# A change to a kernel

A Trainium2 kernel in Tile. Each change is traced through the code before it is run; then its result is given, and at the end why.

## The inputs

From the reference program:

~~~python
D_MODEL = 1024
BATCH = 1
SEQ = 512
DEPTH = 4
N_MIXERS = 4
EPS = 1e-6
CONV_WIDTH = 1024
CONV_K = 3
FOX_HEADS = 8
FOX_HEAD_DIM = 128
FOX_WIDTH = FOX_HEADS * FOX_HEAD_DIM
Q_BLOCK = 128
GDN_HEADS = 8
GDN_HEAD_DIM = 128
GDN_WIDTH = GDN_HEADS * GDN_HEAD_DIM
GDN_CONV_K = 4
GDN_CHUNK = 64
SWA_HEADS = 16
SWA_KV_HEADS = 4
SWA_GROUP = SWA_HEADS // SWA_KV_HEADS
SWA_HEAD_DIM = 64
SWA_WIDTH = SWA_HEADS * SWA_HEAD_DIM
SWA_KV_WIDTH = SWA_KV_HEADS * SWA_HEAD_DIM
WINDOW = 128
ROPE_THETA = 10000.0
N_CONV_LAYERS = (DEPTH + 3) // 4
N_FOX_LAYERS = (DEPTH + 2) // 4
N_GDN_LAYERS = (DEPTH + 1) // 4
N_SWA_LAYERS = DEPTH // 4
DEPTH_2 = 1
N_MEM = 256
SB_HEADS = 8
SB_HEAD_DIM = 64
SB_WIDTH = SB_HEADS * SB_HEAD_DIM
ML_HEADS = 4
ML_HEAD_DIM = 128
ML_WIDTH = ML_HEADS * ML_HEAD_DIM
ML_CONV = 4
ML_CHUNK = 128
XA_HEADS = 4
XA_HEAD_DIM = 128
XA_WIDTH = XA_HEADS * XA_HEAD_DIM
N_BRANCH = 3
D_FF = 2816
FF_CONV = 3
IN_TOTAL = sum(IN_SIZES)
_drawn_inputs = setup_inputs
def setup_inputs(seed=0):
    out = dict(first_inputs(seed))
    for name, value in second_inputs(seed + 1).items():
        if name != "x":
            out[name + "_2"] = value
    return out
def setup_inputs(seed=0):
    import zlib
    import numpy as np
    out = dict(_drawn_inputs(seed))
    spreads = {}
    factors = {'swa_sinks': 8.0,
     'g_mix_2': 4.313,
     'ml_conv_b_2': 64.0,
     'ml_b_i_2': 200.0,
     'ml_g_out_2': 34.358,
     'g_mem_2': 8.0,
     'xa_g_q_2': 8.0,
     'xa_g_k_2': 8.0,
     'g_ffn_2': 13.55,
     'ff_conv_b_2': 27.482}
    for name, (base, spread) in spreads.items():
        noise = np.random.default_rng([zlib.crc32(name.encode()), seed]).standard_normal(out[name].shape)
        drawn = base * np.exp(spread * noise) if base else spread * noise
        out[name] = __import__('jax').numpy.asarray(drawn.astype(out[name].dtype))
    for name, factor in factors.items():
        out[name] = (out[name] * factor).astype(out[name].dtype)
    return out
~~~

## The kernel

This version passes the check below. Parts that the changes do not touch are left out, as marked.

~~~python
import math
from collections import OrderedDict
from contextlib import ExitStack, contextmanager
import numpy as np
import concourse.bass as bass
from concourse import mybir
F32 = mybir.dt.float32
F32R = mybir.dt.float32r
BF16 = mybir.dt.bfloat16
I32 = mybir.dt.int32
AF = mybir.ActivationFunctionType
ALU = mybir.AluOpType
AX = mybir.AxisListType
PSUM = bass.MemoryType.PSUM
DRAM = bass.MemoryType.DRAM
P = 128
S = 512
D = 1024
NK = 8
NT = 4
EPS = 1e-6
NEG = -1e30
NW = 3
# ... lines 24 to 43 left out
def pack(inp):
# ... lines 45 to 73 left out
    blk = lambda at, n: fm_units(w[:, at:at + n], range(n // P))
    alt = lambda a, b: np.stack([a, b], axis=1).reshape(-1, P, 1024)
    gates = blk(4104, 3072)
# ... lines 77 to 122 left out
    off, parts, n = {}, [], 0
    for k, v in cols.items():
        off[k] = (n, v.shape[1])
        n += v.shape[1]
        parts.append(v)
# ... lines 128 to 130 left out
    inv = 10000.0 ** (-np.arange(32) / 32.0)
    cons = {
        "c": OrderedDict(
            ident=np.eye(P),
            ones=np.ones((P, P)),
            freq=np.tile(inv, (P, 1)),
        ),
        "c1": OrderedDict(caus=np.where(i[:, None] >= i[None, :], 0.0, NEG)),
        "c2": OrderedDict(
            half=(i[:, None] % 32 // 16) == (np.arange(32)[None, :] // 16),
            e16=(i[:, None] % 16) == np.arange(16)[None, :],
            strict=np.where(i[:, None] > i[None, :], 0.0, NEG),
            causT=np.where(i[:, None] <= i[None, :], 0.0, NEG),
        ),
        "c3": OrderedDict(band=np.where((rel >= 0) & (rel < P), 0.0, NEG)),
        "c4": OrderedDict(
            causT=np.where(i[:, None] <= i[None, :], 0.0, NEG),
            stri01=i[:, None] < i[None, :],
            striT=np.where(i[:, None] < i[None, :], 0.0, NEG),
            ntri=np.where(i[:, None] >= i[None, :], -1.0, 0.0),
        ),
# ... lines 152 to 160 stand in the diff
        n = 0
        for k, v in d.items():
            coff[k] = (grp, n, v.shape[1])
            n += v.shape[1]
        out[grp] = np.concatenate([np.asarray(v, np.float32) for v in d.values()], axis=1)
    out = OrderedDict((k, np.ascontiguousarray(v)) for k, v in out.items())
    return out, off, coff
class Stream:
    def __init__(self, kb, look=NW - 1):
        self.kb, self.look = kb, look
        self.plan, self.ready, self.pos, self.done = [], [], 0, 0
        self.slot, self.unit = 0, None
    def add(self, src, n, base=0):
        for i in range(n):
            self.plan.append(src if n == 1 else src[base + i])
    def fetch(self):
        kb, nc = self.kb, self.kb.nc
        i = self.done
        self.done += 1
        n = self.plan[i].shape[-1]
        raw = kb.wp.tile([P, 1024], F32, tag="raw", name=f"raw{i}", bufs=3)[:, :n]
        nc.sync.dma_start(raw, self.plan[i])
        hi = kb.wp.tile([P, 1024], F32R, tag="whi", name=f"whi{i}", bufs=NW)[:, :n]
        lo = kb.wp.tile([P, 1024], F32R, tag="wlo", name=f"wlo{i}", bufs=NW)[:, :n]
# ... lines 185 to 190 stand in the diff
        c = slice(self.slot % 8 * P, (self.slot % 8 + 1) * P)
        self.slot += 1
        return self.unit[0][:, c], self.unit[1][:, c]
    def next(self):
        while self.done < min(self.pos + 1 + self.look, len(self.plan)):
            self.fetch()
        r = self.ready[self.pos]
        self.ready[self.pos] = None
# ... lines 199 to 227 stand in the diff
        self.off, self.coff = off, coff
        pool = lambda *a, **k: ctx.enter_context(tc.tile_pool(*a, **k))
        self.cp = pool(name="cp", bufs=1)
        self.wp = pool(name="wp", bufs=4)
        self.ap = pool(name="ap", bufs=1)
        self.gs = pool(name="gs", bufs=2)
        self.pj = pool(name="pj", bufs=3, space=PSUM)
        self.uid = 0
        self.lp = self.sp = self.pa = self.stage = None
        self.stage = ("pa", 4)
        nc = self.nc
        a = aps["cols"]
        self.cols = self.cp.tile([P, a.shape[1]], F32, name="cols")
        nc.scalar.dma_start(self.cols, a)
        self.cons = {}
        self.load_cons("c", self.cp)
        self.ident = self.con("ident")
        self.ones = self.con("ones")
        self.nhalf = self.cp.tile([P, 16], F32, name="nhalf")
        nc.gpsimd.memset(self.nhalf, -0.5)
        self.W = Stream(self)
        self.dp = pool(name="dp", bufs=1, space=DRAM)
        self.identb = self.cp.tile([P, P], BF16, name="identb")
        nc.vector.tensor_copy(self.identb, self.ident)
    def load_cons(self, grp, pool):
        a = self.aps[grp]
        t = pool.tile([P, -(-a.shape[1] // 16) * 16], F32, name=f"cons_{grp}")[:, :a.shape[1]]
        self.nc.gpsimd.dma_start(t, a)
        self.cons[grp] = t
    def col(self, key, j=None):
        o, n = self.off[key]
        return self.cols[:, o:o + n] if j is None else self.cols[:, o + j:o + j + 1]
    def con(self, key):
        grp, o, n = self.coff[key]
        return self.cons[grp][:, o:o + n]
    def n(self, s):
        self.uid += 1
        return f"{s}{self.uid}"
    @contextmanager
    def scope(self, cons=None, banks=5):
        old = self.lp, self.sp, self.pa, self.stage
        with ExitStack() as c:
            self.stage = ("pa", banks)
            if banks:
                self.pa = c.enter_context(self.tc.tile_pool(name=self.n("pa"), bufs=banks, space=PSUM))
# ... lines 273 to 277 left out
        self.lp, self.sp, self.pa, self.stage = old
    def big(self, name, dt=F32, bufs=2, shape=None):
        shape = list(shape or [P, S])
        if len(shape) > 2 or shape[1] % 16 == 0:
            return self.lp.tile(shape, dt, tag=name, name=self.n(name), bufs=bufs)
        n = shape[1]
        return self.lp.tile([shape[0], -(-n // 16) * 16], dt, tag=name, name=self.n(name), bufs=bufs)[:, :n]
    def glob(self, name, dt=F32, bufs=1):
        return self.ap.tile([P, S], dt, tag=name, name=self.n(name), bufs=bufs)
    def small(self, shape, name, bufs=4, dt=F32):
        return self.sp.tile(shape, dt, tag=name, name=self.n(name), bufs=bufs)
    def acc(self, name="pj"):
        return self.pj.tile([P, S], F32, tag="pj", name=self.n(name))
    def att(self, name="pa"):
        tag, bufs = self.stage
        return self.pa.tile([P, S], F32, tag=tag, name=self.n(name), bufs=bufs)
    def mm3(self, out, a, b, start, stop):
        nc = self.nc
        (ah, al), (bh, bl) = a, b
        nc.tensor.matmul(out, ah, bh, start=start, stop=False)
        nc.tensor.matmul(out, ah, bl, start=False, stop=False)
        self.last = nc.tensor.matmul(out, al, bh, start=False, stop=stop)
    def split(self, src, name, scale=None, bufs=8, new=None):
        nc = self.nc
        new = new or self.big
        hi = new(name + "h", F32R, bufs)
        lo = new(name + "l", F32R, bufs)
# ... lines 305 to 312 left out
        wh, wl = self.W.next()
        ps = self.acc()
# ... lines 315 to 319 left out
        ps = self.acc()
# ... lines 321 to 324 left out
        ps = [self.acc() for _ in range(min(nt, 3))]
# ... lines 326 to 337 left out
        self.h, self.sq = [], None
# ... lines 339 to 350 left out
    def rstd_col(self, sq, n, scale=None, nt=NT):
        nc = self.nc
        ps = self.att("ms")
        for t in range(nt):
            nc.tensor.matmul(ps[:, t:t + 1], sq[:, t * P:(t + 1) * P], self.ones[:, 0:1], start=True, stop=True)
        m = self.gs.tile([P, NT], F32, tag="ms", name=self.n("ms"))
        if scale is None:
            nc.vector.tensor_scalar(m[:, :nt], ps[:, :nt], 1.0 / n, EPS, ALU.mult, ALU.add)
        else:
            nc.vector.tensor_mul(m, ps[:, :nt], scale)
            nc.vector.tensor_mul(m, m, scale)
            nc.vector.tensor_scalar(m, m, 1.0 / n, EPS, ALU.mult, ALU.add)
        rc = self.gs.tile([P, 16], F32, tag="rcol", name=self.n("rcol"), bufs=3)[:, :NT]
        nc.gpsimd.tensor_tensor(rc[:, :nt], m[:, :nt], self.nhalf[:, :nt], ALU.pow)
        return rc
    def col_bcast(self, rc, name):
        nc = self.nc
        dg = self.glob("sq")
        for t in range(NT):
            nc.vector.tensor_scalar_mul(dg[:, t * P:(t + 1) * P], self.ident, rc[:, t:t + 1])
        ps = self.att("bc")
        nc.tensor.matmul(ps, self.ones, dg, start=True, stop=True)
        b = self.glob(name)
        nc.scalar.copy(b, ps)
        return b
    def norm_end(self):
        self.rc = self.rstd_col(self.sq, D)
        self.rb = self.col_bcast(self.rc, "rb")
    def silu_z(self, bufs=3):
# ... lines 380 to 385 left out
    def silu_z_tanh(self, bufs=3):
# ... lines 387 to 394 left out
    def gate(self, y, z, col=None):
        nc = self.nc
        gg = self.big("gg", bufs=1)
        if col is None:
            nc.vector.tensor_mul(gg, y, z)
        else:
            nc.vector.scalar_tensor_tensor(gg, y, col, z, ALU.mult, ALU.mult)
        return self.split(gg, "g")
# ... lines 403 to 406 left out
    def out_proj(self, g, gain, scale=None):
# ... lines 408 to 430 left out
        rb = self.rb
        r2 = self.big("r2", bufs=1)
        nc.vector.tensor_mul(r2, rb, rb)
        us = [self.big(f"u{i}", bufs=1, shape=[P, S + 2]) for i in range(2)]
# ... lines 435 to 457 left out
        def get(r, bufs=2):
            b = self.big(name, bufs=bufs)
            nc.sync.dma_start(b, d[r:r + 1, :].to_broadcast([P, S]))
            return b
        return get
    def small_fm(self, n, h):
        hi, lo = self.W.next()
        ps = self.acc()
# ... lines 466 to 469 left out
    def fox_layer(self):
        nc = self.nc
        self.norm_end()
        h, rb, rc = self.h, self.rb, self.rc
        H = 8
# ... lines 475 to 495 left out
        for hd in range(H):
# ... lines 497 to 502 left out
            bias = ncb(hd)
# ... lines 504 to 535 left out
            ops = self.att("o")
# ... lines 537 to 551 left out
    def conv_taps(self, u, key, j, n, name="y", bias=None, bufs=2):
        nc = self.nc
        y = self.big(name, bufs=bufs)
        if bias is None:
            nc.vector.tensor_scalar_mul(y, u[:, 0:S], self.col(f"{key}0", j))
        else:
            nc.vector.tensor_scalar(y, u[:, 0:S], self.col(f"{key}0", j), bias, ALU.mult, ALU.add)
        for t in range(1, n):
            nc.vector.scalar_tensor_tensor(y, u[:, t:t + S], self.col(f"{key}{t}", j), y, ALU.mult, ALU.add)
        return y
    def t4(self, src, name, dst=None):
        ps = self.att(name)
        for t in range(NT):
            c = slice(t * P, (t + 1) * P)
            self.nc.tensor.transpose(ps[:, c], src[:, c], self.ident)
        return ps
    def sumsq4(self, ps, name, tmp="sqs"):
        nc = self.nc
        s = self.big(tmp, bufs=1)
        nc.scalar.activation(s, ps, AF.Square)
        r = self.small([P, NT], name)
        nc.vector.tensor_reduce(r, s.rearrange("p (t d) -> p t d", t=NT), AX.X, ALU.add)
        return r
    def rsqrt_small(self, r, scale, eps, name, n=NT):
        nc = self.nc
        m = self.small([P, n], name + "m")
        nc.vector.tensor_scalar(m, r, scale, eps, ALU.mult, ALU.add)
        o = self.small([P, n], name)
        nc.gpsimd.tensor_tensor(o, m, self.nhalf[:, :n], ALU.pow)
# ... lines 581 to 587 stand in the diff
        strict = self.con("strict").unsqueeze(1).to_broadcast([P, NT, P])
        causT = self.con("causT").unsqueeze(1).to_broadcast([P, NT, P])
# ... lines 590 to 704 stand in the diff
            for t in range(NT):
                c = blk[t]
# ... lines 707 to 823 stand in the diff
        nc.vector.tensor_add(d2, d1[:, :, 0], d1[:, :, 1])
        dd = self.dp.tile([P, NT * B], F32, name=self.n("dd"), tag="dd", bufs=2)
        nc.sync.dma_start(dd, d2.rearrange("p t b -> p (t b)"))
# ... lines 827 to 836 stand in the diff
            for a in (slice(0, 2), slice(2, 4)):
# ... lines 838 to 877 stand in the diff
                w = NT * s
                for lo, pair in rows:
                    for t in range(NT):
                        c = slice(t * s, (t + 1) * s)
# ... lines 882 to 896 stand in the diff
        nc = self.nc
        with ExitStack() as c:
            tp = c.enter_context(self.tc.tile_pool(name="rope", bufs=1))
            pi = tp.tile([P, NT], I32, name="pos_i")
            nc.gpsimd.dma_start(pi, self.aps["pos"])
# ... lines 902 to 904 left out
            for t in range(NT):
                nc.vector.tensor_scalar_mul(ang[:, t], self.con("freq"), pf[:, t:t + 1])
            c1, c2 = 6.28125, 0.0019350051879882812
            c3 = 2 * math.pi - c1 - c2
            big = 1.5 * 2.0 ** 23
            for name, quarter in (("sin", 0.0), ("cos", 0.25)):
                k = tp.tile([P, NT, 32], F32, name=f"k_{name}")
                r = self.cp.tile([P, NT, 32], F32, name=f"rope_{name}")
                nc.vector.tensor_scalar(k, ang, 1.0 / (2 * math.pi), quarter, ALU.mult, ALU.add)
                nc.vector.tensor_scalar_add(k, k, big)
                nc.vector.tensor_scalar_add(k, k, -big)
                nc.vector.scalar_tensor_tensor(r, k, -c1, ang, ALU.mult, ALU.add)
                nc.vector.scalar_tensor_tensor(r, k, -c2, r, ALU.mult, ALU.add)
                nc.vector.scalar_tensor_tensor(r, k, -c3, r, ALU.mult, ALU.add)
                if quarter:
                    nc.vector.tensor_scalar_add(r, r, math.pi / 2)
# ... lines 921 to 923 left out
    def swa_layer(self):
        nc = self.nc
        self.stage = ("s", 2)
        self.norm_end()
        h, rb, rc = self.h, self.rb, self.rc
        cr, sr = self.small([P, NT, 64], "cr", 1), self.small([P, NT, 64], "sr", 1)
        for t in range(NT):
            col = rc[:, t:t + 1]
# ... lines 932 to 935 left out
        def rope(ps, t, n, outs):
            p3 = ps.rearrange("p (n d) -> p n d", n=n)
            a, b = self.big("ra", F32, 1, [P, n, 64]), self.big("rb", F32, 1, [P, n, 64])
            bc = lambda v: v.unsqueeze(1).to_broadcast([P, n, v.shape[1]])
# ... lines 940 to 945 left out
        ps = self.tm(h)
# ... lines 947 to 953 left out
        kT, qT = [], []
# ... lines 955 to 1055 left out
        nc.scalar.activation(s, x, AF.Square, scale=self.col("nwf", m))
# ... lines 1057 to 1065 left out
        rc = self.gs.tile([P, 16], F32, tag="rcol", name=self.n("rcol"), bufs=3)[:, :NT]
        nc.vector.tensor_mul(rc, r1, r2)
        self.rc = rc
        self.rb = self.col_bcast(rc, "rb")
# ... lines 1070 to 1072 left out
        hi, lo = pool.tile([P, NK, 256], F32R, name="mem_hi"), pool.tile([P, NK, 256], F32R, name="mem_lo")
# ... lines 1074 to 1092 left out
        with self.scope(banks=2):
# ... lines 1094 to 1167 left out
        h, rb, rc = self.h, self.rb, self.rc
        out = []
        H = 4
# ... lines 1171 to 1283 left out
        h, rb, rc = self.h, self.rb, self.rc
# ... lines 1285 to 1388 left out
        us = [self.big(f"u{i}", F32, 1, [P, S + 2]) for i in range(3)]
# ... lines 1390 to 1406 left out
def build(tc, aps, off, coff, layers=range(6)):
    with ExitStack() as ctx:
        kb = KB(ctx, tc, aps, off, coff)
        nc = tc.nc
        W = kb.W
        plan = [[("w0", 0, 40)], [("w1", 0, 4), ("w1f", 0, 1), ("w1", 4, 36)], [("w2f", 0, 1), ("w2", 0, 40)], [("w3", 0, 28)],
                [("w4m", 0, 8), ("w4", 0, 4), ("w4f", 0, 1), ("w4", 4, 28), ("w5", 0, 44)], [("w6", 0, 66)]]
# ... lines 1414 to 1417 left out
        kb.x = [aps["xT"][k] for k in range(NK)]
# ... lines 1419 to 1428 left out
        for i in range(4):
            if i in layers:
                if i == 3:
                    kb.mp = ctx.enter_context(tc.tile_pool(name="mp", bufs=1))
# ... lines 1433 to 1436 left out
        if 4 in layers:
            if 3 not in layers:
                kb.mp = ctx.enter_context(tc.tile_pool(name="mp", bufs=1))
# ... lines 1440 to 1447 left out
def kernel(**inputs):
# ... lines 1449 to 1451 left out
    arrays, off, coff = pack(inputs)
    nc = _bacc.Bacc("TRN2", target_bir_lowering=False, num_devices=1)
    aps = {}
    for k, v in arrays.items():
        aps[k] = nc.dram_tensor(f"in_{k}_dram", v.shape, mybir.dt.from_np(v.dtype), kind="ExternalInput").ap()
    aps["out"] = nc.dram_tensor("out_0_dram", (NK, P, S), F32, kind="ExternalOutput").ap()
# ... lines 1458 to 1462 left out
~~~

## The check

Each version is built for the chip and then run in the instruction-level simulator with its race detector on. The run must end, and the outputs must be finite and agree with the reference within bounds. A version can fail by a data race, a semaphore race, a deadlock, NaN or inf, wrong values, a read of memory that it has not written, or a refusal by the build. The simulator fills memory that was never written with NaN and refuses most reads of bytes that still belong to an earlier tile. Tile gives a tile its slot at its first write; tiles of one tag take their slots in the order in which the code first writes them, while other ready work may be reordered; a deadlock over slots is found when the kernel is built.

## Change 1, to the kernel above

~~~diff
--- before.py
+++ after.py
@@ -152,9 +152,9 @@
     }
     for s in (16, 32, 64):
         a, b = i[:, None] // s, i[None, :] // s
-        cons["c2"].update({
-            f"bd{s}": a == b, f"odd{s}": a % 2 == 1, f"even{s}": a % 2 == 0,
-            f"off{s}": (a == b + 1) & (a % 2 == 1)})
+        cons["c2"].update({f"odd{s}": a % 2 == 1, f"even{s}": a % 2 == 0})
+        if s == 16:
+            cons["c2"].update(bd16=a == b, off16=(a == b + 1) & (a % 2 == 1))
     coff = {}
     cons["c4"] = OrderedDict((k + "4", v) for k, v in cons["c4"].items())
     for grp, d in cons.items():
@@ -185,6 +185,28 @@
         nc.scalar.copy(hi, raw)
         nc.vector.tensor_sub(lo, raw, hi.bitcast(F32))
         self.ready.append((hi, lo))
+    def load(self, i):
+        assert i == self.done
+        self.done += 1
+        n = self.plan[i].shape[-1]
+        raw = self.kb.wp.tile([P, 1024], F32, tag="raw", name=f"raw{i}", bufs=3)[:, :n]
+        self.kb.nc.sync.dma_start(raw, self.plan[i])
+        self.ready.append((raw, None))
+    def upper(self, i):
+        kb, (raw, _) = self.kb, self.ready[i]
+        hi = kb.wp.tile([P, 1024], F32R, tag="whi", name=f"whi{i}", bufs=NW)[:, :raw.shape[1]]
+        kb.nc.scalar.copy(hi, raw)
+        self.ready[i] = raw, hi
+    def lower(self, i):
+        kb, (raw, hi) = self.kb, self.ready[i]
+        lo = kb.wp.tile([P, 1024], F32R, tag="wlo", name=f"wlo{i}", bufs=NW)[:, :raw.shape[1]]
+        kb.nc.vector.tensor_sub(lo, raw, hi.bitcast(F32))
+        self.ready[i] = hi, lo
+    def take(self):
+        r = self.ready[self.pos]
+        self.ready[self.pos] = None
+        self.pos += 1
+        return r
     def tile(self):
         if self.slot % 8 == 0:
             self.unit = self.next()
@@ -199,29 +221,61 @@
         self.pos += 1
         return r
 class Weave:
-    def __init__(self):
-        self.t, self.chains = 0.0, []
-    def begin(self, chain):
-        self.chains.append([self.t, chain])
-        self.step(self.chains[-1])
-    def step(self, c):
-        r = next(c[1], None)
-        if r is None:
+    LATENCY = {"PE": 0.25, "ACT": 0.15, "DVE": 0.12, "POOL": 0.2}
+    def __init__(self, **banks):
+        self.now = 0.0
+        self.free_at = dict.fromkeys(self.LATENCY, 0.0)
+        self.banks = {k: [0.0] * n for k, n in banks.items()}
+        self.at, self.val = {}, {}
+        self.chains = []
+        self.busy = dict.fromkeys(self.LATENCY, 0.0)
+    def begin(self, chain, rank=1, filler=False):
+        c = [self.now, chain, None, rank, filler]
+        self.chains.append(c)
+        self.resume(c)
+    def resume(self, c):
+        self.now = c[0]
+        c[2] = next(c[1], None)
+        if c[2] is None:
             self.chains.remove(c)
-            return
-        self.t += r[0]
-        c[0] = self.t + r[1]
-    def run(self, filler, cost):
-        more = True
-        while more or self.chains:
-            c = min(self.chains, key=lambda c: c[0], default=None)
-            if c and c[0] <= self.t:
-                self.step(c)
-            elif more:
-                more = next(filler, self) is not self
-                self.t += cost if more else 0.0
+    def put(self, key, val=True):
+        self.at[key], self.val[key] = self.now, val
+    def release(self, bank):
+        self.banks[bank].append(self.now)
+    def start(self, c):
+        what = c[2]
+        if what[0] == "until":
+            return max([c[0]] + [self.at.get(k, math.inf) for k in what[1:]])
+        if what[0] == "sleep":
+            return c[0]
+        if what[0] == "take":
+            return max(c[0], min(self.banks[what[1]], default=math.inf))
+        t = max(c[0], self.free_at[what[0]])
+        if len(what) > 2:
+            t = max(t, min(self.banks[what[2]], default=math.inf))
+        return t + 0.35 if c[4] else t
+    def run(self):
+        while self.chains:
+            c = min(self.chains, key=lambda c: (self.start(c) if c[2][0] in ("until", "sleep", "take") else max(self.start(c), self.free_at[c[2][0]]), c[3]))
+            t = self.start(c)
+            assert t < math.inf, [(c[2], c[0]) for c in self.chains]
+            what = c[2]
+            if what[0] == "until":
+                c[0] = t
+            elif what[0] == "sleep":
+                c[0] = t + what[1]
+            elif what[0] == "take":
+                self.banks[what[1]].remove(min(self.banks[what[1]]))
+                c[0] = t
             else:
-                self.t = c[0]
+                t -= 0.35 if c[4] else 0.0
+                if len(what) > 2:
+                    self.banks[what[2]].remove(min(self.banks[what[2]]))
+                end = t + what[1]
+                self.free_at[what[0]] = end
+                self.busy[what[0]] += what[1]
+                c[0] = end + (0.0 if c[4] else self.LATENCY[what[0]])
+            self.resume(c)
 class KB:
     def __init__(self, ctx, tc, aps, off, coff):
         self.ctx, self.tc, self.nc, self.aps = ctx, tc, tc.nc, aps
@@ -581,7 +635,7 @@
         return o
     def gdn_layer(self):
         nc = self.nc
-        h = self.h
+        h, W = self.h, self.W
         H, NZ = 8, 2
         blk = [slice(t * P, (t + 1) * P) for t in range(NT)]
         v4 = lambda a: a.rearrange("p (t d) -> p t d", t=NT)
@@ -590,115 +644,159 @@
         us = [self.big(f"u{i}", bufs=1, shape=[P, S + 3]) for i in range(2)]
         for u in us:
             nc.gpsimd.memset(u[:, 0:3], 0.0)
-        weave = Weave()
-        done, g = {}, [None] * H
-        turn = [0]
+        wv = self.weave = Weave(pj=3, pa=2, pb=1, po=1, pc=1, inv=1, w=NW - (W.done - W.pos), raw=3, u=2, z=2, heads=2)
+        g = [None] * H
+        uq = list(us)
         def bank(tag, bufs, name):
             self.stage = (tag, bufs)
             return self.att(name)
         def t4(src, tag, bufs, name):
             self.stage = (tag, bufs)
             return self.t4(src, name)
-        def until(*keys):
-            while any(k not in done for k in keys):
-                yield 0, 0.7
         def norm():
-            yield 0, 2.0
-            self.stage = ("pa", 2)
-            self.rc = self.rstd_col(self.sq, D)
-            yield 0.9, 3.2
-            self.stage = ("pa", 2)
-            self.rb = self.col_bcast(self.rc, "rb")
-            done["rb"] = True
+            yield "sleep", 1.5
+            yield "PE", 0.95, "pa"
+            ps = bank("pa", 2, "ms")
+            for t in range(NT):
+                nc.tensor.matmul(ps[:, t:t + 1], self.sq[:, blk[t]], self.ones[:, 0:1], start=True, stop=True)
+            yield "DVE", 0.15
+            m = self.gs.tile([P, NT], F32, tag="ms", name=self.n("ms"))
+            nc.vector.tensor_scalar(m, ps[:, :NT], 1.0 / D, EPS, ALU.mult, ALU.add)
+            wv.release("pa")
+            yield "POOL", 1.2
+            rc = self.gs.tile([P, 16], F32, tag="rcol", name=self.n("rcol"), bufs=3)[:, :NT]
+            nc.gpsimd.tensor_tensor(rc, m, self.nhalf[:, :NT], ALU.pow)
+            self.rc = rc
+            yield "DVE", 0.8
+            dg = self.glob("sq")
+            for t in range(NT):
+                nc.vector.tensor_scalar_mul(dg[:, blk[t]], self.ident, rc[:, t:t + 1])
+            yield "PE", 0.95, "pa"
+            ps = bank("pa", 2, "bc")
+            nc.tensor.matmul(ps, self.ones, dg, start=True, stop=True)
+            yield "ACT", 0.6
+            self.rb = self.glob("rb")
+            nc.scalar.copy(self.rb, ps)
+            wv.release("pa")
+            wv.put("rb")
         def rates(bps):
-            yield from until("rb")
+            yield "until", "rb"
+            yield "DVE", 0.7
             rows = self.big("E", shape=[40, S])
             xb = self.big("E")
             nc.vector.tensor_mul(xb[:40], bps[:40], self.rb[:40])
+            wv.release("pj")
             nc.gpsimd.memset(rows, 0.0)
-            nc.scalar.activation(rows[:8], xb[:8], AF.Tanh, scale=0.5)
-            nc.vector.tensor_scalar(rows[:8], rows[:8], 0.5, 0.5, ALU.mult, ALU.add)
             A = slice(32, 40)
             nc.vector.tensor_scalar_add(xb[A], xb[A], self.col("gdt")[A])
-            la, lb = self.big("Gb"), xb
+            yield "ACT", 5.5
+            nc.scalar.activation(rows[:8], xb[:8], AF.Tanh, scale=0.5)
+            la, lb = self.big("Gb", bufs=3), xb
             nc.scalar.activation(la[A], xb[A], AF.Abs)
             nc.scalar.preload_act_table_set("natural_log_exp_and_others")
             nc.scalar.activation(la[A], la[A], AF.Exp, scale=-1.0)
             nc.scalar.activation(la[A], la[A], AF.Ln, bias=1.0)
             ea = self.small([P, 1], "ea")
             nc.scalar.activation(ea[A], self.col("gal")[A], AF.Exp)
+            yield "DVE", 4.0
+            nc.vector.tensor_scalar(rows[:8], rows[:8], 0.5, 0.5, ALU.mult, ALU.add)
             nc.vector.tensor_scalar_max(lb[A], xb[A], 0.0)
             nc.vector.tensor_add(lb[A], lb[A], la[A])
             nc.vector.tensor_scalar(lb[A], lb[A], ea[A], -1.0, ALU.mult, ALU.mult)
             for t in range(NT):
                 nc.vector.tensor_tensor_scan(rows[A, blk[t]], self.ones[A], lb[A, blk[t]], 0.0, ALU.mult, ALU.add)
             self.Gb = self.bcast_rows(rows[A], H, "Gb")
-            yield 0, 9.0
+            wv.put("Gb")
+            yield "PE", 0.35, "pa"
             gps = bank("pa", 2, "gc")
             for t in range(NT):
                 nc.tensor.transpose(gps[:, t * 40:(t + 1) * 40], rows[:, blk[t]], self.ident[:40, :40])
+            yield "DVE", 0.7
             gc = self.small([P, NT, 40], "cols", 1)
             nc.vector.tensor_copy(gc, gps[:, :NT * 40].rearrange("p (t c) -> p t c", t=NT))
+            wv.release("pa")
             ng = self.small([P, NT, H], "ng", 1)
             nc.vector.tensor_scalar_mul(ng, gc[:, :, 32:40], -1.0)
             nb = self.small([P, NT, H], "nb", 1)
             nc.vector.tensor_scalar_mul(nb, gc[:, :, 0:8], -1.0)
+            yield "ACT", 0.2
             nbe = self.small([P, NT, H], "nbe", 1)
             nc.scalar.activation(nbe, gc[:, :, 32:40], AF.Exp)
+            yield "DVE", 0.15
             nc.vector.tensor_mul(nbe, nbe, nb)
-            done["rates"] = gc, ng, nb, nbe
-            yield 0.3, 0
+            wv.put("rates", (gc, ng, nb, nbe))
         def conv_silu(ps, i, hd):
-            u = us[turn[0] % 2]
-            turn[0] += 1
+            yield "until", "rb"
+            yield "DVE", 0.65, "u"
+            u = uq.pop(0)
             nc.vector.tensor_mul(u[:, 3:], ps, self.rb)
-            y = self.conv_taps(u, "gw", i * 8 + hd, 4, f"y{i}", bufs=3)
+            wv.release("pj")
+            key = "gw"
+            j = i * 8 + hd
+            y = self.big(f"y{i}", bufs=3)
+            yield "DVE", 0.5
+            nc.vector.tensor_scalar_mul(y, u[:, 0:S], self.col(f"{key}0", j))
+            for t in range(1, 4):
+                yield "DVE", 0.76
+                nc.vector.scalar_tensor_tensor(y, u[:, t:t + S], self.col(f"{key}{t}", j), y, ALU.mult, ALU.add)
+            yield "ACT", 0.6
             nc.scalar.activation(y, y, AF.Silu)
-            return y, u[:, 3:]
+            return y, u
+        def give(u):
+            uq.append(u)
+            wv.release("u")
         def keys(ps, hd):
-            yield from until("rates")
-            gc, ng, nb, nbe = done["rates"]
-            kT, sq = conv_silu(ps, 1, hd)
-            G = self.Gb(hd, 2)
-            dc, dT = self.big("dc", bufs=3), self.big("dT", bufs=3)
-            nc.gpsimd.tensor_sub(v4(dc), strict, v4(G))
-            nc.gpsimd.tensor_add(v4(dT), causT, v4(G))
-            kd = self.small([P, NT], "kd")
-            nc.vector.tensor_add(kd, v4(G)[:, :, P - 1], ng[:, :, hd])
-            nc.scalar.activation(kd, kd, AF.Exp)
-            for t in range(NT):
-                nc.scalar.activation(dc[:, blk[t]], dc[:, blk[t]], AF.Exp, bias=gc[:, t, 32 + hd:33 + hd])
-                nc.scalar.activation(dT[:, blk[t]], dT[:, blk[t]], AF.Exp, bias=ng[:, t, hd:hd + 1])
-            nc.scalar.activation(G, G, AF.Exp)
-            eg = self.small([P, NT], "eg")
-            nc.gpsimd.tensor_copy(eg, v4(G)[:, :, P - 1])
-            yield 0, 6.5
+            kT, u = yield from conv_silu(ps, 1, hd)
+            sq = u[:, 3:]
+            yield "take", "heads"
+            yield "PE", 0.5, "pa"
             kps = t4(kT, "pa", 2, "kt")
             ssk = self.small([P, NT], "ssk", 2)
+            yield "ACT", 0.6
             nc.scalar.activation(sq, kps, AF.Square)
+            yield "DVE", 0.65
             nc.vector.tensor_reduce(ssk, v4(sq), AX.X, ALU.add)
-            rk = self.rsqrt_small(ssk, 1.0, EPS, "rk")
+            give(u)
+            yield "DVE", 0.1
+            m = self.small([P, NT], "rkm")
+            nc.vector.tensor_scalar(m, ssk, 1.0, EPS, ALU.mult, ALU.add)
+            yield "POOL", 1.2
+            rk = self.small([P, NT], "rk")
+            nc.gpsimd.tensor_tensor(rk, m, self.nhalf[:, :NT], ALU.pow)
+            yield "ACT", 1.2
             kn = kT
             for t in range(NT):
                 nc.scalar.activation(kn[:, blk[t]], kps[:, blk[t]], AF.Copy, scale=rk[:, t:t + 1])
-            yield 0.45, 6.0
+            wv.release("pa")
+            yield "PE", 0.5, "pa"
             kps = t4(kn, "pa", 2, "knt")
+            yield "ACT", 0.6
             knT = self.big("knT", bufs=3)
             nc.scalar.copy(knT, kps)
-            done["k", hd] = knT, dT, G
-            yield 0.45, 1.5
+            wv.release("pa")
+            wv.put(("k", hd), knT)
+            yield "until", ("d", hd), "rates"
+            gc, ng, nb, nbe = wv.val["rates"]
+            dc, dT, kd, eg, G = wv.val["d", hd]
+            yield "PE", 0.95, "pa"
             kk = bank("pa", 2, "kk")
             for t in range(NT):
                 nc.tensor.matmul(kk[:, blk[t]], knT[:, blk[t]], knT[:, blk[t]], start=True, stop=True)
+            yield "DVE", 1.1
             for t in range(NT):
                 nc.vector.scalar_tensor_tensor(dc[:, blk[t]], kk[:, blk[t]], nb[:, t, hd:hd + 1], dc[:, blk[t]], ALU.mult, ALU.mult)
-            X = self.block_inverses(dc)
-            nc.gpsimd.tensor_mul(v4(kn)[:, :NT - 1], v4(kn)[:, :NT - 1], kd[:, :NT - 1].unsqueeze(2).to_broadcast([P, NT - 1, P]))
-            yield 0.9, 21.0
+            wv.release("pa")
+            yield "take", "inv"
+            X = yield from self.block_inverses(dc)
+            yield "ACT", 0.9
+            for t in range(NT - 1):
+                nc.scalar.activation(kn[:, blk[t]], kn[:, blk[t]], AF.Copy, scale=kd[:, t:t + 1])
             E = yield from self.unit_inverse_T(dc, X)
-            yield from until(("v", hd), ("q", hd))
-            bv = done["v", hd]
-            At, qd, e2 = done["q", hd]
+            wv.release("inv")
+            yield "until", ("v", hd), ("q", hd)
+            bv = wv.val["v", hd]
+            At, qd, e2 = wv.val["q", hd]
+            yield "take", "po"
             ops = bank("po", 1, "o")
             so = self.small([P, NT], "sso", 2)
             Sx = None
@@ -707,117 +805,216 @@
                 if t == 0:
                     rr = bv[:, c]
                 else:
+                    yield "PE", 0.25, "pc"
                     ks = bank("pc", 1, "ks")
                     nc.tensor.matmul(ks[:, :P], knT[:, c], Sx, start=True, stop=True)
+                    yield "DVE", 0.3
                     rr = self.small([P, P], "r", 2)
                     nc.vector.scalar_tensor_tensor(rr, ks[:, :P], nbe[:, t, hd:hd + 1], bv[:, c], ALU.mult, ALU.add)
-                    nc.tensor.matmul(ops[:, c], qd[:, c], Sx, start=True, stop=False)
-                    yield 0.45, 1.2
+                    wv.release("pc")
+                yield "PE", 0.25, "pc"
                 vn_ps = bank("pc", 1, "vn")
                 nc.tensor.matmul(vn_ps[:, :P], E[:, c], rr, start=True, stop=True)
+                yield "ACT", 0.3
                 vn = self.small([P, P], "vn", 2)
                 nc.scalar.copy(vn, vn_ps[:, :P])
-                yield 0.22, 1.2
+                wv.release("pc")
                 if t < NT - 1:
+                    yield "PE", 0.25, "pc"
                     ds_ps = bank("pc", 1, "ds")
                     nc.tensor.matmul(ds_ps[:, :P], kn[:, c], vn, start=True, stop=True)
+                yield "PE", 0.25 if t == 0 else 0.5
+                if t > 0:
+                    nc.tensor.matmul(ops[:, c], qd[:, c], Sx, start=True, stop=False)
+                nc.tensor.matmul(ops[:, c], At[:, c], vn, start=t == 0, stop=True)
+                if t < NT - 1:
                     Sn = self.small([P, P], "S", 2)
                     if t == 0:
+                        yield "ACT", 0.3
                         nc.scalar.copy(Sn, ds_ps[:, :P])
                     else:
+                        yield "DVE", 0.3
                         nc.vector.scalar_tensor_tensor(Sn, Sx, eg[:, t:t + 1], ds_ps[:, :P], ALU.mult, ALU.add)
+                    wv.release("pc")
                     Sx = Sn
-                nc.tensor.matmul(ops[:, c], At[:, c], vn, start=t == 0, stop=True)
-                jk = self.small([P, P], "jk", 1)
-                nc.scalar.activation(jk, ops[:, c], AF.Square, accum_out=so[:, t:t + 1])
-                if t < NT - 1:
-                    yield 0.45, 1.2
+                wv.begin(squares(ops, so, c, t), 2)
+            yield "sleep", 0.5
+            yield "DVE", 0.1
             m = self.small([P, NT], "rom", 2)
             nc.vector.scalar_tensor_tensor(m, so, 1.0 / P, e2, ALU.mult, ALU.add)
+            yield "POOL", 1.2
             ro = self.small([P, NT], "ro", 2)
             nc.gpsimd.tensor_tensor(ro, m, self.nhalf[:, :NT], ALU.pow)
+            yield "ACT", 1.2
             on = self.big("on", bufs=1)
             for t in range(NT):
                 nc.scalar.activation(on[:, blk[t]], ops[:, blk[t]], AF.Copy, scale=ro[:, t:t + 1])
-            yield 0.25, 5.0
+            wv.release("po")
+            wv.release("heads")
+            yield "PE", 0.5, "pc"
             ot = t4(on, "pc", 1, "ot")
             if hd < H - NZ:
-                g[hd] = self.gate(ot, done["z", hd], self.col("gon"))
+                yield "until", ("z", hd)
+                yield from gated(ot, wv.val["z", hd], hd, self.col("gon"))
+                wv.release("pc")
+                wv.release("z")
             else:
+                yield "ACT", 0.6
                 o = self.big("o", bufs=NZ)
                 nc.scalar.activation(o, ot, AF.Copy, scale=self.col("gon"))
-                done["o", hd] = o
-            yield 0.45, 0
+                wv.release("pc")
+                wv.put(("o", hd), o)
+        def gated(y, z, hd, col=None):
+            yield "DVE", 0.7
+            gg = self.big("gg", bufs=1)
+            if col is None:
+                nc.vector.tensor_mul(gg, y, z)
+            else:
+                nc.vector.scalar_tensor_tensor(gg, y, col, z, ALU.mult, ALU.mult)
+            yield "ACT", 0.6
+            hi, lo = self.big("gh", F32R, 8), self.big("gl", F32R, 8)
+            nc.scalar.copy(hi, gg)
+            yield "DVE", 0.65
+            nc.vector.tensor_sub(lo, gg, hi.bitcast(F32))
+            g[hd] = hi, lo
+        def squares(ops, so, c, t):
+            yield "ACT", 0.4
+            jk = self.small([P, P], "jk", 1)
+            nc.scalar.activation(jk, ops[:, c], AF.Square, accum_out=so[:, t:t + 1])
+        def decays(hd):
+            yield "until", "rates"
+            gc, ng, nb, nbe = wv.val["rates"]
+            G = self.Gb(hd, 3)
+            dc, dT = self.big("dc", bufs=3), self.big("dT", bufs=3)
+            yield "sleep", 2.5
+            yield "POOL", 1.3
+            nc.gpsimd.tensor_sub(v4(dc), strict, v4(G))
+            yield "POOL", 1.3
+            nc.gpsimd.tensor_add(v4(dT), causT, v4(G))
+            yield "DVE", 0.1
+            kd = self.small([P, NT], "kd")
+            nc.vector.tensor_add(kd, v4(G)[:, :, P - 1], ng[:, :, hd])
+            yield "ACT", 3.4
+            nc.scalar.activation(kd, kd, AF.Exp)
+            for t in range(NT):
+                nc.scalar.activation(dc[:, blk[t]], dc[:, blk[t]], AF.Exp, bias=gc[:, t, 32 + hd:33 + hd])
+                nc.scalar.activation(dT[:, blk[t]], dT[:, blk[t]], AF.Exp, bias=ng[:, t, hd:hd + 1])
+            nc.scalar.activation(G, G, AF.Exp)
+            yield "POOL", 0.4
+            eg = self.small([P, NT], "eg")
+            nc.gpsimd.tensor_copy(eg, v4(G)[:, :, P - 1])
+            wv.put(("d", hd), (dc, dT, kd, eg, G))
         def values(ps, hd):
-            yield from until("rates")
-            gc = done["rates"][0]
-            vT, _ = conv_silu(ps, 2, hd)
-            yield 0, 6.0
+            vT, u = yield from conv_silu(ps, 2, hd)
+            give(u)
+            yield "until", "rates"
+            gc = wv.val["rates"][0]
+            yield "PE", 0.5, "pa"
             vps = t4(vT, "pa", 2, "vt")
+            yield "ACT", 1.2
             for t in range(NT):
                 nc.scalar.activation(vT[:, blk[t]], vps[:, blk[t]], AF.Copy, scale=gc[:, t, hd:hd + 1])
-            done["v", hd] = vT
-            yield 0.45, 0
+            wv.release("pa")
+            wv.put(("v", hd), vT)
         def queries(ps, hd):
-            yield from until("rates")
-            qT, sq = conv_silu(ps, 0, hd)
+            qT, u = yield from conv_silu(ps, 0, hd)
+            sq = u[:, 3:]
+            yield "ACT", 0.6
             nc.scalar.activation(sq, qT, AF.Square)
-            yield 0, 6.5
-            yield from until(("k", hd))
-            knT, dT, G = done["k", hd]
+            yield "PE", 0.95, "pa"
+            ps = bank("pa", 2, "ss")
+            for t in range(NT):
+                nc.tensor.matmul(ps[:, t:t + 1], sq[:, blk[t]], self.ones[:, 0:1], start=True, stop=True)
+            give(u)
+            yield "DVE", 0.15
+            e2 = self.small([P, NT], "e2")
+            nc.vector.tensor_scalar(e2, ps[:, :NT], P * EPS, P * EPS * EPS, ALU.mult, ALU.add)
+            wv.release("pa")
+            yield "until", ("k", hd), ("d", hd)
+            knT = wv.val["k", hd]
+            dc, dT, kd, eg, G = wv.val["d", hd]
+            yield "PE", 0.95, "pa"
             kq = bank("pa", 2, "kq")
             for t in range(NT):
                 nc.tensor.matmul(kq[:, blk[t]], knT[:, blk[t]], qT[:, blk[t]], start=True, stop=True)
+            yield "DVE", 0.65
             At = dT
             nc.vector.tensor_mul(At, kq, dT)
-            ps = bank("pa", 2, "ss")
-            for t in range(NT):
-                nc.tensor.matmul(ps[:, t:t + 1], sq[:, blk[t]], self.ones[:, 0:1], start=True, stop=True)
-            e2 = self.small([P, NT], "e2")
-            nc.vector.tensor_scalar(e2, ps[:, :NT], P * EPS, P * EPS * EPS, ALU.mult, ALU.add)
+            wv.release("pa")
+            yield "POOL", 1.3
             nc.gpsimd.tensor_mul(qT, qT, G)
-            done["q", hd] = At, qT, e2
-            yield 1.8, 0
+            wv.put(("q", hd), (At, qT, e2))
         def gates(ps, hd):
-            yield from until("rb")
+            yield "until", "rb"
+            yield "take", "z"
+            yield "DVE", 0.65
             z = self.big("z", bufs=2)
             nc.vector.tensor_mul(z, ps, self.rb)
+            wv.release("pj")
+            yield "ACT", 0.6
             nc.scalar.activation(z, z, AF.Silu)
-            done["z", hd] = z
+            wv.put(("z", hd), z)
             if hd >= H - NZ:
-                yield from until(("o", hd))
-                g[hd] = self.gate(done["o", hd], z)
+                yield "until", ("o", hd)
+                yield from gated(wv.val["o", hd], z, hd)
+                wv.release("z")
+        todo = [(f, hd) for hd in range(H) for f in ((keys, values, queries, gates) if hd < H - NZ else (keys, values, queries))]
+        todo += [(gates, hd) for hd in range(H - NZ, H)]
+        first = W.pos
+        def weights():
+            for i in range(W.done, first + len(todo) + 1 + 2):
+                yield "take", "raw"
+                W.load(i)
+                wv.begin(halves(i), 1)
+        def halves(i):
+            yield "sleep", 4.0
+            n = W.plan[i].shape[-1] / 1024
+            yield "ACT", 0.1 + 0.9 * n, "w"
+            W.upper(i)
+            yield "DVE", 0.1 + 1.06 * n
+            W.lower(i)
+            wv.release("raw")
+            wv.put(("w", i))
         def projections():
-            hi, lo = self.W.next()
-            ps = self.acc()
-            for k in range(NK):
-                c = slice(k * 40, (k + 1) * 40)
-                self.mm3(ps[:40, :], (hi[:, c], lo[:, c]), h[k], k == 0, k == NK - 1)
-                yield
-            weave.begin(rates(ps))
-            last = [(gates, hd) for hd in range(H - NZ, H)]
-            todo = [(f, hd) for hd in range(H) for f in ((keys, values, queries, gates) if hd < H - NZ else (keys, values, queries))]
-            for f, hd in todo + last:
-                wh, wl = self.W.next()
+            for n, (f, hd) in enumerate([(rates, None)] + todo):
+                i = first + n
+                if i >= loaded:
+                    yield "until", ("w", i)
+                wh, wl = W.take()
+                m = 40 if f is rates else P
+                yield "take", "pj"
                 ps = self.acc()
                 for k in range(NK):
-                    c = slice(k * P, (k + 1) * P)
-                    self.mm3(ps, (wh[:, c], wl[:, c]), h[k], k == 0, k == NK - 1)
-                    yield
-                weave.begin(f(ps, hd))
-        with self.tc.manual_schedule(engines={mybir.EngineType.PE}):
-            weave.begin(norm())
-            weave.run(projections(), 0.69)
+                    yield "PE", 0.70
+                    c = slice(k * m, (k + 1) * m)
+                    self.mm3(ps[:m, :], (wh[:, c], wl[:, c]), h[k], k == 0, k == NK - 1)
+                wv.release("w")
+                if f is rates:
+                    wv.begin(rates(ps), 0)
+                else:
+                    if f is keys:
+                        wv.begin(decays(hd), 2)
+                    wv.begin(f(ps, hd), 1)
+        loaded = W.done
+        E = mybir.EngineType
+        with self.tc.manual_schedule(engines={E.PE, E.Activation, E.DVE, E.Pool, E.SP}):
+            wv.begin(weights(), 1)
+            wv.begin(norm(), 0)
+            wv.begin(projections(), 3, True)
+            wv.run()
+        print("weave: gdn", round(wv.now, 1), {k: round(v, 1) for k, v in wv.busy.items()})
         self.stage = ("pa", 2)
         self.out_proj(g, "nw3")
     def block_inverses(self, N):
         nc = self.nc
         B = 16
         v4 = lambda a: a.rearrange("p (t d) -> p t d", t=NT)
+        yield "ACT", 1.0
         d1 = self.small([P, NT, 2, B], "d1", 1)
         for r in range(4):
             c = slice(32 * r, 32 * r + 32)
             nc.scalar.copy(d1[c].rearrange("p t a b -> p t (a b)"), v4(N)[c, :, c])
+        yield "DVE", 0.4
         half = self.con("half").rearrange("p (a b) -> p a b", a=2).unsqueeze(1).to_broadcast([P, NT, 2, B])
         nc.vector.tensor_mul(d1, d1, half)
         d2 = self.small([P, NT, B], "d2", 2)
@@ -827,10 +1024,13 @@
         lb = self.small([P, B, NT, B], "lb", 1)
         src = dd.rearrange("(b i) f -> b (i f)", i=B).unsqueeze(1).to_broadcast([P // B, B, B * NT * B])
         nc.sync.dma_start(lb.rearrange("p i t j -> p (i t j)"), src)
+        yield "POOL", 0.4
         X = self.small([P, NT, B], "X", 2)
         nc.gpsimd.tensor_copy(X, self.con("e16").unsqueeze(1).to_broadcast([P, NT, B]))
         tmp = self.small([P, NT, B], "tmp", 2)
+        yield "sleep", 5.0
         for j in range(B - 1):
+            yield "DVE", 0.47
             n = B - 1 - j
             for a in (slice(0, 2), slice(2, 4)):
                 nc.vector.tensor_mul(tmp[:, a, :n], lb[:, j + 1:, a, j].rearrange("p i t -> p t i"), X[:, a, j:j + 1].to_broadcast([P, 2, n]))
@@ -838,40 +1038,51 @@
                 nc.vector.tensor_add(X[:, a, j + 1:], X[:, a, j + 1:], tmp[:, a, :n])
         return X
     def unit_inverse_T(self, N, X):
-        nc = self.nc
+        nc, wv = self.nc, self.weave
+        v4 = lambda a: a.rearrange("p (t d) -> p t d", t=NT)
         def bank(name):
             self.stage = ("pb", 1)
             return self.att(name)
-        v4 = lambda a: a.rearrange("p (t d) -> p t d", t=NT)
+        yield "POOL", 1.1
         off = self.small([P, S], "off", 1)
         nc.gpsimd.tensor_mul(v4(off), v4(N), self.con("off16").unsqueeze(1).to_broadcast([P, NT, P]))
         for s in (16, 32, 64):
             X2 = self.big("E", shape=[P, NT, P]) if s == 64 else self.small([P, NT, 2 * s], f"X{2 * s}", 1)
-            nc.gpsimd.tensor_scalar_mul(X2[:, :, :s], X, self.con(f"even{s}"))
             if s == 16:
+                yield "DVE", 0.65
                 full = self.small([P, S], "full", 1)
                 nb = P // s
                 nc.vector.tensor_mul(full.rearrange("p (t b i) -> p t b i", t=NT, i=s), X.unsqueeze(2).to_broadcast([P, NT, nb, s]),
                                      self.con(f"bd{s}").rearrange("p (b i) -> p b i", i=s).unsqueeze(1).to_broadcast([P, NT, nb, s]))
+                yield "PE", 0.5, "pb"
                 self.stage = ("pb", 1)
                 ps = self.t4(full, "Dt")
+                yield "ACT", 0.6
                 Dm = self.small([P, S], "Dm", 1)
                 nc.scalar.copy(Dm, ps)
-                yield 0.45, 1.2
+                wv.release("pb")
+                yield "PE", 0.95, "pb"
                 zp = bank("z")
                 z = self.small([P, NT * s], "zt", 1)
                 for t in range(NT):
                     nc.tensor.matmul(zp[:, t * s:(t + 1) * s], off[:, t * P:(t + 1) * P], X[:, t], start=True, stop=True)
+                yield "ACT", 0.25
                 nc.scalar.copy(z, zp[:, :NT * s])
-                yield 0.9, 1.0
+                wv.release("pb")
+                yield "ACT", 0.3
+                nc.scalar.activation(X2[:, :, :s], X, AF.Copy, scale=self.con(f"even{s}"))
+                yield "PE", 0.95, "pb"
                 ep = bank("e")
                 for t in range(NT):
                     nc.tensor.matmul(ep[:, t * s:(t + 1) * s], Dm[:, t * P:(t + 1) * P], z[:, t * s:(t + 1) * s], start=True, stop=True)
+                yield "DVE", 0.25
                 ev = ep[:, :NT * s].rearrange("p (t c) -> p t c", t=NT)
                 nc.vector.scalar_tensor_tensor(X2[:, :, s:], X, self.con(f"odd{s}"), ev, ALU.mult, ALU.add)
-                yield 0.9, 2.0
+                wv.release("pb")
             else:
+                yield "ACT", 0.35
                 nc.scalar.activation(X2[:, :, s:], X, AF.Copy, scale=self.con(f"odd{s}"))
+                yield "PE", 1.3 if s == 32 else 1.1, "pb"
                 dz = bank("dz")
                 Dz = self.small([P, S], "Dm", 1)
                 rows = [(slice(r, r + s), slice(r, r + 2 * s)) for r in range(0, P, 2 * s)]
@@ -882,15 +1093,21 @@
                         nc.tensor.matmul(dz[lo, c], X[pair, t], self.ident[pair, lo], start=True, stop=True)
                         c = slice(w + t * s, w + (t + 1) * s)
                         nc.tensor.matmul(dz[lo, c], N[pair, t * P + lo.start:t * P + lo.stop], X2[pair, t, s:], start=True, stop=True)
+                yield "ACT", 0.3 * len(rows) + 0.2
+                for lo, pair in rows:
                     nc.scalar.copy(Dz[lo, :2 * w], dz[lo, :2 * w])
-                yield 1.2, 1.2
+                wv.release("pb")
+                yield "PE", 0.8, "pb"
                 ep = bank("e")
                 for lo, pair in rows:
                     for t in range(NT):
                         c = slice(t * s, (t + 1) * s)
                         nc.tensor.matmul(ep[lo, c], Dz[lo, c], Dz[lo, w + t * s:w + (t + 1) * s], start=True, stop=True)
+                yield "ACT", 0.3 * len(rows) + 0.4
+                nc.scalar.activation(X2[:, :, :s], X, AF.Copy, scale=self.con(f"even{s}"))
+                for lo, pair in rows:
                     nc.scalar.copy(X2[lo, :, s:], ep[lo, :w].rearrange("p (t c) -> p t c", t=NT))
-                yield 0.7, 2.0
+                wv.release("pb")
             X = X2
         return X.rearrange("p t c -> p (t c)")
     def rope_tables(self):
~~~

### Trace

**Step 1. The hunks in order.**
- Constants: `c2` keeps `odd`/`even` for 16, 32 and 64, but `bd` and `off` only for 16.
- `Stream`: `load`, `upper`, `lower` and `take` split a fetch over tags `raw` (3), `whi` and `wlo` (NW = 3).
- `Weave`: becomes a timed model with engine clocks and counted tokens (`pj`, `pa`, `pb`, `po`, `pc`, `inv`, `w`, `raw`, `u`, `z`, `heads`).
- `gdn_layer`: every chain yields engine and cost; `decays`, `squares` and `gated` are new; `Gb` goes from 2 to 3 buffers; all five queues are placed in manual order.
- `block_inverses` and `unit_inverse_T`: the first becomes a generator, as the second already was; the `even` scaling moves from Pool to ACT, and PSUM copies follow the whole matmul group.

**Step 2. Are the dropped constants still read?** `bd{s}` is read only under `if s == 16`, and `off16` is the only `off`. `even{s}` is `[P, 1]`, because `a` comes from `i[:, None] // s`, so `scale=self.con(f"even{s}")` is a per-partition pointer operand. The Trainium skill's ScalarE page allows such a scale. This closes.

**Step 3. Weights.** `w=NW - (W.done - W.pos)` counts the free pairs. With two units preloaded it is 1, and each `take` is followed after eight products by `wv.release("w")`, so at most three pairs live. `raw` is taken before `load` and released after `lower`. `todo` has 24 + 6 + 2 = 32 entries, so loads run to `first + 35`: 33 are consumed and two remain ready for `out_proj`. `assert i == self.done` holds because nothing in the weave calls `next`. Closed.

**Step 4. PSUM.** Tokens 3 + 2 + 1 + 1 + 1 make eight banks. `kt`: taken at `yield "PE", 0.5, "pa"`, last read by the four `AF.Copy`, then released. `ds`: taken, then held over the `ops` products until `Sn` is written. `ot`: released after `gated`, or for heads 6 and 7 after the copy into `o`. Each next tile of a tag is therefore first written after the last emitted access of the one before. Closed.

**Step 5. Small single buffers.** `off`, `full`, `Dm`, `zt`, `X32` and `X64` have one buffer, and all lie between `yield "take", "inv"` and `wv.release("inv")`. `E` has two slots: `xb` and `rows` first, then one `X2` per head, limited by `heads=2`. `z` has its own token. These close.

**Step 6. Is `so` complete before it is read?** After the last chunk, `wv.begin(squares(ops, so, c, t), 2)` starts a separate chain that wants ACT at rank 2. The head then does `yield "sleep", 0.5`, `yield "DVE", 0.1`, and reads `so`. `squares` performs no `put`, and the head has no `until` on it. If model ACT is booked more than 0.5 beyond that moment (`decays` books 3.4, `halves` 1.0, `kn` 1.2) and DVE is free, `m` is emitted before the write of `so[:, 3:4]`. Tile derives dependencies from traced order, so the read would then precede its producer and find an unwritten column. This remains open: it depends on the modelled clocks for eight heads.

**Step 7. Which tiles have no token?** `dc` and `dT` (`bufs=3`) are made in `decays(hd)`, which starts as soon as `keys` of that head is projected: `if f is keys: wv.begin(decays(hd), 2)`. It waits only for `"rates"`. `y0`, `y1` and `y2` (`bufs=3`) are made in `conv_silu`, gated only by `rb` and a `u`. None waits for `heads`.
Heads 0, 1 and 2 take the three `dT` slots. Head 3 needs slot 0, whose last access is `At[:, c]` in head 0's last `ops` product (`At = dT`). Likewise `y1` of head 3 needs `kn` of head 0, read by `ds` at t = 2.

**Step 8. What happens if head hd+3 is emitted too early?** All five queues follow emission order, which `manual_schedule` now covers. Pool's `tensor_add(v4(dT), ...)` would wait for a PE product emitted later. The ACT exponentials of `decays(hd+3)` wait for that Pool write. Head hd's remaining `nc.scalar.copy(vn, ...)` stands behind them on ACT, and the awaited product needs `vn`. This is a cycle, reported at build. The change used to leave ACT, DVE and Pool to the scheduler; only PE was fixed before.

**Step 9. Do other tokens hold decays back?** While heads hd and hd+1 run, `keys(hd+2)` keeps a `u` at `yield "take", "heads"`. `values(hd+2)` and `queries(hd+2)` use the other `u` and give it back. `gates(hd+2)` holds one `pj` waiting for `z`. Two `pj` remain, so `keys(hd+3)` can be projected and `decays(hd+3)` begins. Nothing structural stops it.

**Step 10. Does the model get there?** PE work per head is about 4 × 5.6 = 22.4 of projection plus about 13 of chain work, roughly 36. The `inv` section is serial: block part about 16 with its fifteen `0.47 + 0.12` steps and 5.0 sleep, the unit part about 17, so about 34 without contention. DVE carries about 29 and ACT about 27 per head, which stretches `inv` beyond 36.
First trip: `rates` ready near 22, `inv(0)` from about 35 to 75, head 0 done near 95; `decays(3)` after 13 units plus some chain work, also near 95. Middle: `inv(1)` done near 115, head 1 near 135; `decays(4)` near 135. Last: head 4 near 250, while `decays(7)`, after 28 units, comes near 230, since heads 6 and 7 have only three units each. These are rough sums, but the lag grows toward the end and the margin is not protected.

**Step 11. Remaining places.** `gg` has one buffer without a token; each `gated` comes only after its own head's last chunk (the two late `gates` wait for `("o", hd)`) and needs about 2.5, so overlap is unlikely. `Gb` of head hd+3 needs `queries(hd)`, finished early. `jk` is only written, in order on ACT. `eg`, `kd` and `e2` have four slots.

**Step 12. Weighing.** At least two orders rest on modelled time alone: `so` against `squares`, and the three-slot `dc`/`dT`/`y` tiles against a head that runs late. The second is met first, because it is found when the kernel is built. The clock sums are approximate and could fall on the safe side for both, so a pass stays well possible. The forecast is a slot deadlock between `decays(hd+3)` and the tail of head hd.

Verdict before the run: it deadlocks (chance of passing: 42 in 100).

### Result

The version deadlocked.

~~~text
DeadlockException: Deadlock detected!
Tile x1230_7803 (needed by I-7804, InstDMACopy from kernel.py::459) is waiting for a slot of tag 'x' of pool 'ap' (bufs=3); all of that tag's slots are held by x1212_7675, x1218_7717, x1224_7760.
Tile y1834_5770 (needed by I-5783, InstTensorScalarPtr from kernel.py::738) is waiting for a slot of tag 'y1' of pool 'lp557' (bufs=3); all of that tag's slots are held by y1630_4530, y1701_4956, y1777_5387.
Tile raw108_5802 (needed by I-5803, InstDMACopy from kernel.py::193) is waiting for a slot of tag 'raw' of pool 'wp' (bufs=3); all of that tag's slots are held by raw105_5521, raw106_5586, raw107_5682.
Tile dT837_5774 (needed by I-5813, InstTensorTensor from kernel.py::893) is waiting for a slot of tag 'dT' of pool 'lp557' (bufs=3); all of that tag's slots are held by dT633_4534, dT698_4948, dT774_5375.
If the tiles on a line above must be live at the same time, raise bufs= for their tag or give some of them another tag.
  line 1675, in kernel: with _tile.TileContext(nc) as tc:
~~~

## Trying a fix

Steps 7 and 8 found it: dT837 waits on dT633, dT698 and dT774, and y1834 on y1630, y1701 and y1777. The raw108 and x1230 lines likely follow. An emitted-end key supplies the missing order; step 6's so gets keys too, and step 11's gg gets a token.

~~~diff
--- before.py
+++ after.py
@@ -645,5 +645,7 @@
         for u in us:
             nc.gpsimd.memset(u[:, 0:3], 0.0)
-        wv = self.weave = Weave(pj=3, pa=2, pb=1, po=1, pc=1, inv=1, w=NW - (W.done - W.pos), raw=3, u=2, z=2, heads=2)
+        wv = self.weave = Weave(pj=3, pa=2, pb=1, po=1, pc=1, inv=1, w=NW - (W.done - W.pos), raw=3, u=2, z=2, heads=2, gg=1)
+        for i in range(-3, 0):
+            wv.put(("end", i))
         g = [None] * H
         uq = list(us)
@@ -727,5 +729,5 @@
             wv.put("rates", (gc, ng, nb, nbe))
         def conv_silu(ps, i, hd):
-            yield "until", "rb"
+            yield "until", "rb", ("end", hd - 3)
             yield "DVE", 0.65, "u"
             u = uq.pop(0)
@@ -838,6 +840,7 @@
                     wv.release("pc")
                     Sx = Sn
-                wv.begin(squares(ops, so, c, t), 2)
-            yield "sleep", 0.5
+                wv.begin(squares(ops, so, c, t, hd), 2)
+            wv.put(("end", hd))
+            yield ("until", *[("sq", hd, t) for t in range(NT)])
             yield "DVE", 0.1
             m = self.small([P, NT], "rom", 2)
@@ -866,4 +869,5 @@
                 wv.put(("o", hd), o)
         def gated(y, z, hd, col=None):
+            yield "take", "gg"
             yield "DVE", 0.7
             gg = self.big("gg", bufs=1)
@@ -877,11 +881,13 @@
             yield "DVE", 0.65
             nc.vector.tensor_sub(lo, gg, hi.bitcast(F32))
+            wv.release("gg")
             g[hd] = hi, lo
-        def squares(ops, so, c, t):
+        def squares(ops, so, c, t, hd):
             yield "ACT", 0.4
             jk = self.small([P, P], "jk", 1)
             nc.scalar.activation(jk, ops[:, c], AF.Square, accum_out=so[:, t:t + 1])
+            wv.put(("sq", hd, t))
         def decays(hd):
-            yield "until", "rates"
+            yield "until", "rates", ("end", hd - 3)
             gc, ng, nb, nbe = wv.val["rates"]
             G = self.Gb(hd, 3)
~~~

A head now writes dc, dT, Gb and y tiles only after the last emitted product of the head three before, so three slots suffice. The waits hold at most pj banks, which the older head's recurrence does not need, and no u. The squares are emitted before so is read. No space is added. The new order could still expose another single-buffer tile or a fault the build deadlock hid, but the printed counts fit. Chance of passing: 82 in 100.

The patched version passed the check.

The pass confirms that the slot orders now close; the patched version was not run on a chip. The patch cures the deadlock and keeps the five-queue weave. The `end` key holds a head's `conv_silu` and `decays` until the last product of the head three back has been emitted, though `dc` and `Gb` may need less. The `("sq", hd, t)` keys and the `gg` token were not run alone. The `raw` and `x` lines are read as consequences, which the pass bears out.

## Why change 1 failed

The rule comes from the message and the fixed order: in queues that may not reorder, an instruction that waits for a slot must not stand ahead of the work on which the freeing of that slot depends. Before the change only PE was placed by hand; Activation, DVE, Pool and SP were ordered by the scheduler, which could let an older head's ready work go first. `Weave` counts tokens for banks, `raw`, `u`, `z` and `heads`, but had none for `y0`, `y1`, `y2`, `dc` and `dT`.

On a chip. The build stops while the instructions are being ordered, so no program exists and nothing reaches a chip.

The trace in hindsight. The forecast was right. Steps 7 and 8 decided it, and the pass with an order on those tiles bears them out. Step 9 holds: its conclusion that nothing structural stops `decays(hd+3)` stands.

Step 10's clock sums were rough guesses; the result settles that the margin fails, and its message names tiles, not heads.

Step 4 closes the `po` bank too early: `squares` also reads `ops`, and in change 1 nothing but modelled time puts that read before `wv.release("po")`. The `sq` keys of the patch order it.

Step 6's doubt, `so` read before the last `squares`, is not settled by the deadlock. The patched version orders it with a key per chunk, and its pass does not show whether the half-unit sleep would have been enough. The same goes for step 11's `gg`.

To carry over. When a change fixes the order of more engines by a modelled schedule, check for every tile tag with limited slots that the tile's first write is emitted after the last access of the tile whose slot it needs. A counted token or a completion key gives that order, its own or one that encloses the tile, as `inv` does for `off`; so does an order that the code's own dependencies already force.
